# Order of the Vector engine's work inside a step of the pipelined attention, SSM-output and router loop

A Trainium2 kernel in raw Bass, reviewed for correctness before it was run.

## The reference

~~~python
import math
import jax, jax.numpy as jnp
from jax import lax
import numpy as np
D_MODEL = 1024
BATCH = 1
SEQ = 512
DEPTH = 1
GRID_W = 64
HEAD_DIM = 64
ATTN_WIDTH = D_MODEL // 2
N_ATTN_HEADS = ATTN_WIDTH // HEAD_DIM
N_KV_HEADS = N_ATTN_HEADS // 4
KV_WIDTH = N_KV_HEADS * HEAD_DIM
SSM_WIDTH = D_MODEL // 2
SSM_HEAD_DIM = 64
SSM_HEADS = SSM_WIDTH // SSM_HEAD_DIM
SSM_GROUPS = 2
SSM_STATE = 128
SSM_CHUNK = 128
CONV_K = 5
XBC_WIDTH = SSM_WIDTH + 2 * SSM_GROUPS * SSM_STATE
D_MIX = ATTN_WIDTH + SSM_WIDTH
IN_SPLITS = (ATTN_WIDTH,
             ATTN_WIDTH + KV_WIDTH,
             ATTN_WIDTH + 2 * KV_WIDTH,
             ATTN_WIDTH + 2 * KV_WIDTH + SSM_WIDTH,
             ATTN_WIDTH + 2 * KV_WIDTH + SSM_WIDTH + XBC_WIDTH)
IN_WIDTH = IN_SPLITS[-1] + 2 * SSM_HEADS
Q_BLOCK = 128
ROPE_THETA = 10000.0
ROPE_AXIS_DIM = HEAD_DIM // 2
N_EXPERTS = 32
TOP_K = 4
D_EXPERT = D_MODEL
SWIGLU_LIMIT = 7.0
SWIGLU_ALPHA = 1.702
MOE_BLOCK = 128
EPS = 1e-6
kernel_name = "hymba_ssd_axial_gqa_moe_encoder"
def rms_norm(x, gain):
    xf = x.astype(jnp.float32)
    y = xf * lax.rsqrt(jnp.mean(xf * xf, axis=-1, keepdims=True) + EPS)
    return (y * gain.astype(jnp.float32)).astype(x.dtype)
def axial_rope_tables(seq_len):
    rows = seq_len // GRID_W
    row = jnp.repeat(jnp.arange(rows, dtype=jnp.float32), GRID_W)
    col = jnp.tile(jnp.arange(GRID_W, dtype=jnp.float32), rows)
    inv_freq = ROPE_THETA ** (-jnp.arange(0, ROPE_AXIS_DIM, 2, dtype=jnp.float32) / ROPE_AXIS_DIM)
    ang_r = row[:, None] * inv_freq
    ang_c = col[:, None] * inv_freq
    return jnp.cos(ang_r), jnp.sin(ang_r), jnp.cos(ang_c), jnp.sin(ang_c)
def rope_1d(x, cos, sin):
    x1, x2 = jnp.split(x, 2, axis=-1)
    c = cos[:, None, :].astype(x.dtype)
    s = sin[:, None, :].astype(x.dtype)
    return jnp.concatenate([x1 * c - x2 * s, x2 * c + x1 * s], axis=-1)
def axial_rope(x, tables):
    cr, sr, cc, sc = tables
    return jnp.concatenate([rope_1d(x[..., :ROPE_AXIS_DIM], cr, sr),
                            rope_1d(x[..., ROPE_AXIS_DIM:], cc, sc)], axis=-1)
def block_attention(q, k, v):
    b, l, h, d = q.shape
    g = h // N_KV_HEADS
    nb = l // Q_BLOCK
    scale = 1.0 / math.sqrt(d)
    qb = q.reshape(b, nb, Q_BLOCK, N_KV_HEADS, g, d).transpose(1, 0, 2, 3, 4, 5)
    def one_block(qi):
        s = jnp.einsum('bqkgd,bskd->bkgqs', qi, k).astype(jnp.float32) * scale
        p = jax.nn.softmax(s, axis=-1).astype(v.dtype)
        return jnp.einsum('bkgqs,bskd->bqkgd', p, v)
    o = lax.map(one_block, qb)
    return o.transpose(1, 0, 2, 3, 4, 5).reshape(b, l, h * d)
def ssd_chunked(x, dt, a, bm, cm):
    b, l, h, p = x.shape
    n = bm.shape[-1]
    c = l // SSM_CHUNK
    x = x.reshape(b, c, SSM_CHUNK, h, p)
    dt = dt.reshape(b, c, SSM_CHUNK, h)
    bm = bm.reshape(b, c, SSM_CHUNK, h, n)
    cm = cm.reshape(b, c, SSM_CHUNK, h, n)
    a_cum = jnp.cumsum(jnp.moveaxis(dt * a, 2, -1), axis=-1)
    xdt = x * dt[..., None]
    seg = a_cum[..., :, None] - a_cum[..., None, :]
    tri = jnp.tril(jnp.ones((SSM_CHUNK, SSM_CHUNK), dtype=bool))
    decay = jnp.exp(jnp.where(tri, seg, -jnp.inf))
    cb = jnp.einsum('bcqhn,bcshn->bchqs', cm, bm)
    y_diag = jnp.einsum('bchqs,bcshp->bcqhp', cb * decay, xdt)
    decay_to_end = jnp.exp(a_cum[..., -1:] - a_cum)
    states = jnp.einsum('bcshn,bchs,bcshp->bchpn', bm, decay_to_end, xdt)
    chunk_decay = jnp.exp(a_cum[..., -1])
    def step(carry, inp):
        st, dec = inp
        return carry * dec[..., None, None] + st, carry
    init = jnp.zeros((b, h, p, n), jnp.float32)
    _, prev = lax.scan(step, init, (jnp.moveaxis(states, 1, 0), jnp.moveaxis(chunk_decay, 1, 0)))
    prev = jnp.moveaxis(prev, 0, 1)
    y_off = jnp.einsum('bcqhn,bchpn,bchq->bcqhp', cm, prev, jnp.exp(a_cum))
    return (y_diag + y_off).reshape(b, l, h, p)
def ssm_branch(z, xbc, dt_raw, conv_w, conv_b, dt_bias, a_log, d_skip, norm_gain):
    b, l, _ = xbc.shape
    f32 = jnp.float32
    xbc = lax.conv_general_dilated(xbc, conv_w[:, None, :].astype(xbc.dtype), window_strides=(1,),
                                   padding=[(CONV_K // 2, CONV_K // 2)],
                                   dimension_numbers=('NWC', 'WIO', 'NWC'),
                                   feature_group_count=XBC_WIDTH) + conv_b
    xbc = jax.nn.silu(xbc)
    xs, bm, cm = jnp.split(xbc, [SSM_WIDTH, SSM_WIDTH + SSM_GROUPS * SSM_STATE], axis=-1)
    rep = SSM_HEADS // SSM_GROUPS
    xs = xs.reshape(b, l, SSM_HEADS, SSM_HEAD_DIM).astype(f32)
    bm = jnp.repeat(bm.reshape(b, l, SSM_GROUPS, SSM_STATE).astype(f32), rep, axis=2)
    cm = jnp.repeat(cm.reshape(b, l, SSM_GROUPS, SSM_STATE).astype(f32), rep, axis=2)
    dt = jax.nn.softplus(dt_raw.astype(f32).reshape(b, l, 2, SSM_HEADS) + dt_bias.astype(f32))
    a = -jnp.exp(a_log.astype(f32))
    y_fwd = ssd_chunked(xs, dt[:, :, 0], a[0], bm, cm)
    flip = lambda t: jnp.flip(t, axis=1)
    y_bwd = flip(ssd_chunked(flip(xs), flip(dt[:, :, 1]), a[1], flip(bm), flip(cm)))
    y = y_fwd + y_bwd + xs * d_skip.astype(f32)[:, None]
    y = y.reshape(b, l, SSM_WIDTH) * jax.nn.silu(z.astype(f32))
    y = rms_norm(y.reshape(b, l, SSM_GROUPS, SSM_WIDTH // SSM_GROUPS),
                 norm_gain.reshape(SSM_GROUPS, SSM_WIDTH // SSM_GROUPS))
    return y.reshape(b, l, SSM_WIDTH).astype(z.dtype)
def moe_ffn(h, w_router, b_router, w_gate, b_gate, w_up, b_up, w_down, b_down):
    b, l, d = h.shape
    t = h.reshape(-1, d)
    n_tok = t.shape[0]
    logits = (t @ w_router + b_router).astype(jnp.float32)
    top_val, top_idx = lax.top_k(logits, TOP_K)
    top_w = jax.nn.softmax(top_val, axis=-1)
    n_assign = n_tok * TOP_K
    flat_e = top_idx.reshape(-1)
    flat_tok = jnp.repeat(jnp.arange(n_tok, dtype=jnp.int32), TOP_K)
    flat_w = top_w.reshape(-1)
    counts = jnp.bincount(flat_e, length=N_EXPERTS)
    padded = (counts + MOE_BLOCK - 1) // MOE_BLOCK * MOE_BLOCK
    pad_end = jnp.cumsum(padded)
    pad_start = pad_end - padded
    start = jnp.cumsum(counts) - counts
    order = jnp.argsort(flat_e)
    sorted_e = flat_e[order]
    dest = pad_start[sorted_e] + jnp.arange(n_assign) - start[sorted_e]
    n_rows = n_assign + N_EXPERTS * MOE_BLOCK
    row_tok = jnp.zeros((n_rows,), jnp.int32).at[dest].set(flat_tok[order])
    row_w = jnp.zeros((n_rows,), jnp.float32).at[dest].set(flat_w[order])
    n_blocks = n_rows // MOE_BLOCK
    block_e = jnp.minimum(jnp.searchsorted(pad_end, jnp.arange(n_blocks) * MOE_BLOCK, side='right'),
                          N_EXPERTS - 1)
    xs = t[row_tok].reshape(n_blocks, MOE_BLOCK, d)
    def expert_block(args):
        xb, e = args
        g = xb @ w_gate[e] + b_gate[e]
        u = xb @ w_up[e] + b_up[e]
        g = jnp.minimum(g, SWIGLU_LIMIT)
        u = jnp.clip(u, -SWIGLU_LIMIT, SWIGLU_LIMIT)
        act = g * jax.nn.sigmoid(SWIGLU_ALPHA * g) * (u + 1.0)
        return act @ w_down[e] + b_down[e]
    ys = lax.map(expert_block, (xs, block_e)).reshape(n_rows, d)
    out = jnp.zeros_like(t).at[row_tok].add(ys * row_w[:, None].astype(t.dtype))
    return out.reshape(b, l, d)
def setup_inputs(seed: int = 0) -> dict:
    key = jax.random.key(seed)
    ks = jax.random.split(key, 24)
    f32 = jnp.float32
    nrm = lambda k, shape, s: jax.random.normal(k, shape, f32) * s
    gain = lambda k, shape: 1.0 + 0.02 * jax.random.normal(k, shape, f32)
    dt0 = jnp.exp(jax.random.uniform(ks[7], (DEPTH, 2, SSM_HEADS), f32) * (math.log(0.1) - math.log(0.001)) + math.log(0.001))
    return {
        "x": nrm(ks[0], (BATCH, SEQ, D_MODEL), 1.0),
        "norm_mix": gain(ks[1], (DEPTH, D_MODEL)),
        "w_in": nrm(ks[2], (DEPTH, D_MODEL, IN_WIDTH), D_MODEL ** -0.5),
        "q_norm": gain(ks[3], (DEPTH, HEAD_DIM)),
        "k_norm": gain(ks[4], (DEPTH, HEAD_DIM)),
        "conv_w": nrm(ks[5], (DEPTH, CONV_K, XBC_WIDTH), CONV_K ** -0.5),
        "conv_b": nrm(ks[6], (DEPTH, XBC_WIDTH), 0.02),
        "dt_bias": dt0 + jnp.log(-jnp.expm1(-dt0)),
        "a_log": jnp.log(jax.random.uniform(ks[8], (DEPTH, 2, SSM_HEADS), f32, 1.0, 16.0)),
        "d_skip": gain(ks[9], (DEPTH, SSM_HEADS)),
        "ssm_norm": gain(ks[10], (DEPTH, SSM_WIDTH)),
        "attn_norm": gain(ks[11], (DEPTH, ATTN_WIDTH)),
        "w_out": nrm(ks[12], (DEPTH, D_MIX, D_MODEL), D_MIX ** -0.5),
        "norm_ffn": gain(ks[13], (DEPTH, D_MODEL)),
        "w_router": nrm(ks[14], (DEPTH, D_MODEL, N_EXPERTS), D_MODEL ** -0.5),
        "b_router": nrm(ks[15], (DEPTH, N_EXPERTS), 0.01),
        "w_gate": nrm(ks[16], (DEPTH, N_EXPERTS, D_MODEL, D_EXPERT), D_MODEL ** -0.5),
        "b_gate": nrm(ks[17], (DEPTH, N_EXPERTS, D_EXPERT), 0.01),
        "w_up": nrm(ks[18], (DEPTH, N_EXPERTS, D_MODEL, D_EXPERT), D_MODEL ** -0.5),
        "b_up": nrm(ks[19], (DEPTH, N_EXPERTS, D_EXPERT), 0.01),
        "w_down": nrm(ks[20], (DEPTH, N_EXPERTS, D_EXPERT, D_MODEL), D_EXPERT ** -0.5),
        "b_down": nrm(ks[21], (DEPTH, N_EXPERTS, D_MODEL), 0.01),
    }
def reference(x, norm_mix, w_in, q_norm, k_norm, conv_w, conv_b, dt_bias, a_log, d_skip,
              ssm_norm, attn_norm, w_out, norm_ffn, w_router, b_router, w_gate, b_gate,
              w_up, b_up, w_down, b_down):
    b, l, _ = x.shape
    rope = axial_rope_tables(l)
    for i in range(DEPTH):
        hn = rms_norm(x, norm_mix[i])
        proj = hn @ w_in[i]
        q, k, v, z, xbc, dt_raw = jnp.split(proj, IN_SPLITS, axis=-1)
        q = axial_rope(rms_norm(q.reshape(b, l, N_ATTN_HEADS, HEAD_DIM), q_norm[i]), rope)
        k = axial_rope(rms_norm(k.reshape(b, l, N_KV_HEADS, HEAD_DIM), k_norm[i]), rope)
        v = v.reshape(b, l, N_KV_HEADS, HEAD_DIM)
        attn = rms_norm(block_attention(q, k, v), attn_norm[i])
        ssm = ssm_branch(z, xbc, dt_raw, conv_w[i], conv_b[i], dt_bias[i], a_log[i],
                         d_skip[i], ssm_norm[i])
        x = x + jnp.concatenate([attn, ssm], axis=-1) @ w_out[i]
        x = x + moe_ffn(rms_norm(x, norm_ffn[i]), w_router[i], b_router[i], w_gate[i], b_gate[i],
                        w_up[i], b_up[i], w_down[i], b_down[i])
    return x
_drawn_inputs = setup_inputs
def setup_inputs(seed=0):
    import zlib
    import numpy as np
    out = dict(_drawn_inputs(seed))
    spreads = {}
    factors = {'d_skip': 13.317, 'b_router': 2.782, 'b_gate': 8.0, 'b_up': 24.381, 'b_down': 8.0}
    for name, (base, spread) in spreads.items():
        noise = np.random.default_rng([zlib.crc32(name.encode()), seed]).standard_normal(out[name].shape)
        drawn = base * np.exp(spread * noise) if base else spread * noise
        out[name] = __import__('jax').numpy.asarray(drawn.astype(out[name].dtype))
    for name, factor in factors.items():
        out[name] = (out[name] * factor).astype(out[name].dtype)
    return out
~~~

## The kernel before

This version deadlocked:

~~~text
DeadlockException: Deadlock detected!
simulate(): machine quiescent with 24 timeline(s) still parked — deadlock:
  core 0 I-1793: parked on SemWait { wait: SyncWait { sync_type: semaphore, id: 100, ant_name: Some("psum_full0"), wait_mode: sem_ge_imm, wait_value: Some(19), wait_reg: None }, receive_overhead_ns: 8 }
  core 0 I-2673: parked on SemWait { wait: SyncWait { sync_type: semaphore, id: 103, ant_name: Some("psum_full3"), wait_mode: sem_ge_imm, wait_value: Some(17), wait_reg: None }, receive_overhead_ns: 8 }
  core 0 I-2675: parked on DeviceAcquire { device: Engine { engine: Activation, component: WAIT_STAGE }, role: OTHER, parts: DeviceParts { mask: 65535, mode: 0 } }
  core 0 I-2677: parked on DeviceAcquire { device: Engine { engine: Activation, component: WAIT_STAGE }, role: OTHER, parts: DeviceParts { mask: 65535, mode: 0 } }
  core 0 I-2679: parked on DeviceAcquire { device: Engine { engine: Activation, component: WAIT_STAGE }, role: OTHER, parts: DeviceParts { mask: 65535, mode: 0 } }
  core 0 I-2681: parked on DeviceAcquire { device: Engine { engine: Activation, component: WAIT_STAGE }, role: OTHER, parts: DeviceParts { mask: 65535, mode: 0 } }
  core 0 I-2683: parked on DeviceAcquire { device: Engine { engine: Activation, component: WAIT_STAGE }, role: OTHER, parts: DeviceParts { mask: 65535, mode: 0 } }
  core 0 I-2685: parked on DeviceAcquire { device: Engine { engine: Activation, component: WAIT_STAGE }, role: OTHER, parts: DeviceParts { mask: 65535, mode: 0 } }
[cut]
~~~

Parts that the change does not touch are left out, as marked.

~~~python
import concourse.bass as bass
from concourse import mybir
from collections import namedtuple
from contextlib import ExitStack
import numpy as np
F32 = mybir.dt.float32
F32R = mybir.dt.float32r
I32 = mybir.dt.int32
U32 = mybir.dt.uint32
ALU = mybir.AluOpType
ACT = mybir.ActivationFunctionType
AX = mybir.AxisListType
P = 128
SEQ, DM = 512, 1024
NT = SEQ // P
KT = DM // P
HD = 64
NH, NKV = 8, 2
SH, SG, SN = 8, 2, 128
HPG = SH // SG
AW = NH * HD
KVW = NKV * HD
SW = SH * HD
GW = SW // SG
XBC = SW + 2 * SG * SN
CONV = 5
# ... lines 27 to 29 left out
INW = DT0 + 2 * SH
CT = XBC // P
NE, TOPK = 32, 4
DE = DM
EPS = 1e-6
LIMIT, ALPHA = 7.0, 1.702
GRID_W = 64
IW = 52
KP = 2
PIECES = KT // KP
NRING = 17
SLOT = 4096
NQ = 4
QW = DM // NQ
TOK = 32
MAX_GROUPS = 4
MAX_OVER = NE + SEQ * TOPK // P
GROUP = 16
FAR = 8192.0
RANK_GROUPS = [3, 3] + [5] * 2 + [4] * 3 + [3] * 7 + [2] * 15 + [1] * 3
FIXED = 2
PACE = 2.65
# ... lines 52 to 60 left out
RANK_AT = positions()
GROUPS_AT = [RANK_GROUPS[r] for r in RANK_AT]
# ... lines 63 to 71 left out
VISITS, AT = visits()
NV = len(VISITS)
OVER_TABLE = ("o", None, 0)
# ... lines 75 to 107 left out
TURNING = turning_uses()
UNITS = product_units()
STREAM = weight_stream()
SETS = 3
RING_AT = (0, 1, 12, 13, 16, 4, 5, 6, 7, 8, 2, 14, 15, 10, 11, 3, 9)
OVER_USES = [("d", 0), ("r", 0), ("x", 0), ("x", 1), ("a", 0), ("a", 1)]
C_LE, C_GE, C_GT, C_LT, C_ID, C_ONE, C_IOTA = (n * P for n in range(7))
C_REP = 7 * P
C_GM = C_REP + P
C_EPS = C_GM + MAX_GROUPS
C_ROW = C_EPS + 1
C_Q4 = C_ROW + 1
C_QB = C_Q4 + 1
C_RK = C_QB + 1
C_CAP = C_RK + 1
C_KCOL = C_CAP + 1
C_KROW = C_KCOL + 1
C_TOK = C_KROW + NE
C_FOLD = C_TOK + NT
C_COS = C_FOLD + 2 * SH
C_SIN = C_COS + NT * HD
C_END = C_SIN + NT * HD
# ... lines 130 to 161 left out
def units():
# ... lines 163 to 172 left out
    for s in range(STEPS):
        if s < NPAIR:
            u += [f"s{s}a", f"s{s}b"]
        if 1 <= s <= NPAIR:
            u += [f"p{s - 1}a", f"p{s - 1}b"]
        if turn_at(s, RS, 4) is not None:
            u += [f"rs{turn_at(s, RS, 4)}"]
        if turn_at(s, TS, 2) is not None:
            u += [f"ts{turn_at(s, TS, 2)}"]
        if turn_at(s, YO, 2) is not None:
            i = turn_at(s, YO, 2)
            u += [f"yf{i}"] * (i > 0) + [f"yb{i}"] * (i < NT - 1)
        if turn_at(s, OS, 2) is not None:
            u += [f"os{turn_at(s, OS, 2)}{h}" for h in "ab"]
        for first, names in ((OP, ("an{}", "op{}a", "op{}b", "th{}a")), (TH, ("th{}b",)), (LG, ("lg{}",))):
            if turn_at(s, first, 4) is not None:
                t = turn_at(s, first, 4)
                for name in names:
# ... lines 191 to 194 left out
CHANNELS = (6, 7, 4, 5, 0, 1, 2, 3)
NPAIR = NT * NH // 2
YO, TS, OS = 1, 3, 5
RS, OP, TH, LG = 5, 6, 7, 8
STEPS = LG + 4 * (NT - 1) + 1
# ... lines 200 to 202 left out
def hybrid_layer(nc, d, out, hn):
    ctx = ExitStack()
    with ctx:
        def sem(name):
            return ctx.enter_context(nc.semaphore(name))
        big = ctx.enter_context(nc.sbuf_tensor("ring", [P, 8 * SLOT], F32))
        ring, rows = big[:, 0:6 * SLOT], big[:, 6 * SLOT:8 * SLOT]
        REST = 20440
        rest = ctx.enter_context(nc.sbuf_tensor("rest", [P, REST], F32))
# ... lines 212 to 232 left out
        NPAR = 8 + 8 + CONV * CT + 4 + 4 + 8
        pcol = take(NPAR)
        pc_mix, pc_cb, pc_cw = pcol[:, 0:8], pcol[:, 8:16], pcol[:, 16:16 + CONV * CT]
        pc_att, pc_ssm, pc_ffn = pcol[:, 56:60], pcol[:, 60:64], pcol[:, 64:72]
        hTm = cut(rows[:, 0:SLOT], KT, SEQ)
        xsb_w = rows[:, SLOT:2 * SLOT]
# ... lines 239 to 265 left out
        QKW = (NH + NKV) * HD
# ... lines 267 to 274 left out
        rsT, sqT = (xc_w[:, n * 512:n * 512 + 512] for n in (2, 3))
        mixsT = [cut(xc_w[:, n * 512:n * 512 + 512], SH // 2, P) for n in (4, 5)]
        ssq = take(NT); rstd = take(NT)
        dt_w = take(4 * NT * 16)
# ... lines 279 to 332 left out
        pair = [ctx.enter_context(nc.psum_tensor(f"pair{n}", [P, 1024], F32)) for n in range(4)]
        bank = [pair[n // 2][:, n % 2 * 512:n % 2 * 512 + 512] for n in range(8)]
        RINGB = 7
# ... lines 336 to 340 left out
        def wait_full(eng, u):
            turn, b = where[u]
            eng.wait_ge(psum_full[b], turn + 1)
            return bank[b]
        def freed(ins, u):
            ins.then_inc(psum_free[where[u][1]], 1)
        def wait_taken(eng, u):
# ... lines 348 to 394 left out
        def bc(row, n=P):
            return row.partition_broadcast(n)
        def over(ap, k):
            return ap.unsqueeze(2).to_broadcast([P, ap.shape[1], k])
        def times(ap, k):
            return ap.unsqueeze(1).to_broadcast([P, k, ap.shape[1]])
        WEIGHTS = ("w_gate", "w_up", "w_down")
        def piece_source(m, e, r):
            return d[WEIGHTS[m]][0, e].rearrange("(r p k) n -> r p k n", p=P, k=KP)[r]
        BIASES = ("b_gate", "b_up", "b_down")
# ... lines 405 to 429 left out
        def at_least(eng, sem_, n):
            if not (isinstance(n, int) and n <= 0):
                eng.wait_ge(sem_, n)
        def turn_bank(b):
# ... lines 434 to 458 left out
        def turned_rows(vi):
            return hT_b[0] if vi.j is None else hT_x if vi.off else hT_b[vi.j % 2]
        def sg_rows(vi):
            return sg_x if vi.off else sg_b
        def before_same_kind(vi):
            if vi.j is None or vi.n == 0:
                return None
            return next((w for w in every_visit[vi.n - 1::-1] if (w.off > 0) == (vi.off > 0)), None)
        def before_turned(vi):
            if vi.j is None:
                return None
            if vi.off:
# ... lines 471 to 490 left out
        def _(sp):
# ... lines 492 to 547 left out
            store_normed(1)
            wait_full(sp, f"os{NT - 1}b")
            for n in (8, 9):
                load(n, STREAM[n][1])
# ... lines 552 to 568 left out
            for n in range(NRING, len(STREAM)):
                m, j, r = STREAM[n]
                if j not in held:
                    if j == FIXED:
                        sp.wait_ge(s_tab, 1)
# ... lines 574 to 590 left out
        def _(pool):
# ... lines 592 to 594 left out
            for c in range(NT):
                for di, mask in enumerate((c_gt, c_lt)):
                    for g in range(SG):
# ... lines 598 to 602 left out
                        nc.gpsimd.tensor_tensor(
                            out=sm[k % 2], in0=times(mask, HPG),
                            in1=over(da[:, c, di * SH + g * HPG:di * SH + (g + 1) * HPG], P),
                            op=ALU.mult).then_inc(s_sm, 1)
                        k += 1
# ... lines 608 to 613 left out
            for c in range(NT):
                nc.gpsimd.tensor_tensor(out=cut(xs[:, c, :], SH, HD), in0=cut(xs[:, c, :], SH, HD), in1=over(dsk, HD),
                                        op=ALU.mult).then_inc(s_skip, 1)
            for c in range(NT):
# ... lines 618 to 622 left out
            pool.wait_ge(s_wr, 16)
            nc.gpsimd.tensor_tensor(out=wr, in0=wr, in1=over(pc_ffn, NE), op=ALU.mult).then_inc(s_wrg, 1)
            wait_full(pool, f"yf{NT - 1}")
            wait_full(pool, f"os{NT - 1}b")
            nc.gpsimd.memset(xc_w[:, 2 * DM:4 * DM], 0.0).then_inc(s_zero, 1)
            pool.wait_ge(s_zero, 1)
            pool.wait_ge(s_of, NPAIR)
            p = nc.gpsimd
            p.tensor_copy(payload[:, :, :, 0], over(tok_c, NE)).then_inc(s_pay, 1)
            pool.wait_ge(s_hst, 16 * NT)
            def gather(vi):
                pool.wait_ge(s_idx, vi.n + 1)
                if back := before(vi, 2):
                    wait_turned(pool, back.turns["x", 1])
                if not isinstance(vi.n, int):
                    pool.sem_inc(s_moves, 1)
                c = vi.G * TOK
# ... lines 640 to 643 left out
            def scatter(vi):
                pool.wait_ge(s_y, vi.n + 1)
                at_least(pool, s_scat, vi.scattered * 16)
                if not isinstance(vi.n, int):
                    pool.sem_inc(s_moves, 1)
                for g in range(vi.G):
# ... lines 650 to 682 left out
        def _(act):
# ... lines 684 to 691 left out
            LN_AND_EXP = "natural_log_exp_and_others"
# ... lines 693 to 709 left out
            for n, ch in enumerate(CHANNELS):
                if n >= 2:
                    act.wait_ge(s_conv, n - 1)
                ps = wait_full(act, f"xb{ch}")
                freed(nc.scalar.activation(xpad[:, n % 2, 2:2 + SEQ], ps[:, :], ACT.Copy), f"xb{ch}")
                if n:
                    conv_sigmoid(n - 1)
            conv_sigmoid(CT - 1)
            def copy_out(u, dst, n=512):
                ps = wait_full(act, u)
                src = ps[:, 0:n]
                if len(dst.shape) == 3:
                    src = cut(src, dst.shape[1], dst.shape[2])
                freed(nc.scalar.activation(dst, src, ACT.Copy), u)
            def take_qkv(t):
                act.wait_ge(s_qss, 1)
# ... lines 726 to 729 left out
                link(nc.scalar.activation(qk[:, AW:QKW], ps[:, 0:KVW], ACT.Copy))
                freed(nc.scalar.activation(vs[:, t, :], ps[:, KVW:2 * KVW], ACT.Copy), f"kv{t}")
                wait_taken(act, f"q{t}")
                nc.scalar.activation(qk2, qk, ACT.Square).then_inc(s_qsq, 1)
# ... lines 734 to 739 left out
            def decays(c):
                if c == NT:
                    return
                for di in "fb":
                    for g in range(SG):
# ... lines 745 to 750 left out
                        ps = wait_full(act, copy_exp)
                        freed(nc.scalar.activation(eseg[k % 2], cut(ps[:, :], HPG, P), ACT.Exp), copy_exp)
                        seg[0] += 1
            nc.scalar.preload_act_table_set(LN_AND_EXP)
            take_qkv(0)
            take_qkv(1)
            for c in range(NT):
                ps = wait_full(act, f"cs{c}")
                freed(nc.scalar.activation(ex[:, c, :], ps[:, 0:48], ACT.Exp), f"cs{c}")
            take_heads(0)
            for c in range(NT):
# ... lines 762 to 784 left out
            for s in range(STEPS):
                if turn_at(s, OP, 4) is not None:
                    i = turn_at(s, OP, 4)
                    act.wait_ge(s_ofree, i + 1)
# ... lines 789 to 791 left out
                if s < NPAIR:
# ... lines 793 to 795 left out
                    for h in range(2):
                        ps = wait_full(act, f"s{s}{'ab'[h]}")
                        head = s % 4 * 2 + h
                        freed(nc.scalar.activation(probs[s % 2 * 2 + h], ps[:, :], ACT.Exp, scale=HD ** -0.5,
                                                   bias=nb[s % 2][:, h:h + 1],
                                                   accum_out=sums[:, s // 4 % 2, head:head + 1]), f"s{s}{'ab'[h]}")
                if 1 <= s <= NPAIR:
# ... lines 803 to 805 left out
                    ps = wait_full(act, f"p{n}a")
                    freed(nc.scalar.activation(probsT[n % 2 * 2], cut(ps[:, :], NT, P), ACT.Copy), f"p{n}a")
                if turn_at(s, RS, 4) is not None:
                    i = turn_at(s, RS, 4)
                    if i:
                        act.wait_ge(s_ofree, i)
                    copy_out(f"rs{i}", rsT)
                if turn_at(s, YO + 1, 2) is not None:
                    i = turn_at(s, YO + 1, 2)
                    act.wait_ge(s_ys, i + 1)
# ... lines 816 to 819 left out
                    rms(nrs[:, 1, i * SG:(i + 1) * SG], nss[:, 1, i * SG:(i + 1) * SG], GW).then_inc(s_yn, 1)
                if turn_at(s, OP, 4) is not None:
                    t = turn_at(s, OP, 4)
                    ps = wait_full(act, f"an{t}")
                    freed(nc.scalar.activation(nrs[:, 0, t:t + 1], ps[:, 0:1], ACT.Ln, scale=1.0 / AW, bias=eps_c), f"an{t}")
                    wait_taken(act, f"an{t}")
                    nc.scalar.activation(nrs[:, 0, t:t + 1], nrs[:, 0, t:t + 1], ACT.Exp, scale=-0.5).then_inc(s_an, 1)
# ... lines 827 to 896 left out
        def _(dve):
# ... lines 898 to 907 left out
            ps = wait_full(dve, "par")
            freed(v.tensor_copy(pcol, ps[:, 0:NPAR]), "par")
            wait_taken(dve, "par")
            for t in range(NT + 1):
# ... lines 912 to 917 left out
                if t:
                    for h in range(2):
                        u = f"xT{t - 1}{'ab'[h]}"
                        ps = wait_full(dve, u)
                        freed(tt(hTm[:, 4 * h:4 * h + 4, (t - 1) * P:t * P], cut(ps[:, :], 4, P),
                                 over(pc_mix[:, 4 * h:4 * h + 4], P)), u)
            dve.wait_ge(s_rows, 16 * 6)
            v.tensor_copy(cut(gains[:, 0:AW], NH, HD), times(qk[:, 0:HD], NH))
            v.tensor_copy(cut(gains[:, AW:AW + KVW], NKV, HD), times(qk[:, HD:2 * HD], NKV)).then_inc(s_qss, 1)
            ps = wait_full(dve, "dt")
            freed(v.tensor_copy(dtT, ps[:, :]), "dt")
            ps = wait_full(dve, "dtr")
            freed(tt(dtr, cut(ps[:, 0:NT * 16], NT, 16), times(dtb, NT), ALU.add), "dtr")
            wait_taken(dve, "dtr")
            v.scalar_tensor_tensor(out=dta, in0=dtr, scalar=-1.0, in1=dtr, op0=ALU.mult,
# ... lines 933 to 957 left out
            def rotate(t):
                dve.wait_ge(s_qsq, t + 1)
                v.tensor_reduce(out=qss, in_=cut(qk2, 10, HD), axis=AX.X, op=ALU.add).then_inc(s_qss, 1)
                dve.wait_ge(s_qrs, t + 1)
                link(tt(cut(qk, 10, HD), cut(qk, 10, HD), over(qrs, HD)))
                link(tt(qk, qk, gains))
                link(tt(cut(qk2, 10, HD), cut(qk, 10, HD), times(cos_t[:, t, :], 10)))
# ... lines 965 to 970 left out
                        ins = tt(cut(qk3, 10, HD)[:, :, o:o + 16], cut(qk, 10, HD)[:, :, i_:i_ + 16],
                                 times(sin_t[:, t, o:o + 16], 10))
                link(ins)
                k3, k2 = (cut(b[:, AW:QKW], NKV, HD).unsqueeze(2).to_broadcast([P, NKV, 2, HD]) for b in (qk3, qk2))
                v.tensor_tensor(out=kd, in0=k3, in1=k2, op=ALU.add)
                tt(qk3[:, 0:AW], qk3[:, 0:AW], qk2[:, 0:AW], ALU.add).then_inc(s_rot, 1)
            def by_head(ap):
                return cut(ap, SH, HD)
            seg = [0]
            def chunk(c):
                if c:
                    dve.wait_ge(s_g, 4 * c)
                ps = wait_full(dve, f"cb{c}")
                tt(cut(cbm[:, 0, :], SG, P), cut(ps[:, 0:SG * P], SG, P), times(c_le, SG))
                freed(tt(cut(cbm[:, 1, :], SG, P), cut(ps[:, 0:SG * P], SG, P), times(c_ge, SG)), f"cb{c}")
                wait_taken(dve, f"tx{c}")
                if c == 1:
                    wait_full(dve, f"z{NT - 1}")
                elif c >= 2:
                    wait_full(dve, f"{'sf' if c == 2 else 'sb'}{c - 2}")
                else:
                    wait_taken(dve, f"cs{NT - 1}")
                xdtf, xdtb, xwf, xwb = xd[c % 2]
                link(tt(by_head(xdtf), by_head(xs[:, c, :]), over(dtv[:, c, 0:SH], HD)))
                link(tt(by_head(xdtb), by_head(xs[:, c, :]), over(dtv[:, c, SH:2 * SH], HD)))
                tt(by_head(xwf), by_head(xdtf), over(ex[:, c, 16:24], HD))
                tt(by_head(xwb), by_head(xdtb), over(ex[:, c, 24:32], HD)).then_inc(s_xdt, 1)
                wait_taken(dve, f"cb{c}")
                for di in range(2):
                    for g in range(SG):
                        k = seg[0]
                        wait_taken(dve, f"sg{c}{'fb'[di]}{g}")
                        if c >= 2 and k % 4 == 0:
                            wait_full(dve, f"yd{c - 2}")
                        tt(gdec[c % 2][k % 4], eseg[k % 2], times(cbm[:, di, g * P:(g + 1) * P], HPG)).then_inc(s_g, 1)
                        seg[0] += 1
            def states(c):
                if c < NT - 1:
                    ps = wait_full(dve, f"sf{c}")
                    if c == 0:
                        wait_full(dve, f"z{NT - 1}")
                        freed(v.tensor_copy(prevf[1], ps[:, :]), "sf0")
                        wait_taken(dve, "sf0")
                    else:
                        link(tt(by_head(prevf[c + 1]), by_head(prevf[c]), over(ex[:, c, 32:40], HD)))
                        freed(tt(prevf[c + 1], ps[:, :], prevf[c + 1], ALU.add), f"sf{c}")
                        wait_taken(dve, f"sf{c}")
                if c:
                    ps = wait_full(dve, f"sb{c}")
                    freed(v.tensor_copy(prevb[c - 1], ps[:, :]), f"sb{c}")
                    wait_taken(dve, f"sb{c}")
            rotate(0)
            rotate(1)
            rotate(2)
            rotate(3)
            chunk(0)
            for c in range(NT):
                if c < NT - 1:
                    chunk(c + 1)
                states(c)
            def carry_back():
                link(tt(by_head(ytmp[0]), by_head(prevb[2]), over(ex[:, 2, 40:48], HD)))
                link(tt(prevb[1], prevb[1], ytmp[0], ALU.add))
                link(tt(by_head(ytmp[0]), by_head(prevb[1]), over(ex[:, 1, 40:48], HD)))
                tt(prevb[0], prevb[0], ytmp[0], ALU.add).then_inc(s_prev, 1)
                dve.wait_ge(s_prev, 1)
            def combine(i):
                dve.wait_ge(s_y0, i + 1)
                total = ydsb[:, i, :]
                for name, col, has in (("yf", 0, i > 0), ("yb", 8, i < NT - 1)):
                    if has:
                        ps = wait_full(dve, f"{name}{i}")
                        freed(tt(by_head(ytmp[1]), by_head(ps[:, :]), over(ex[:, i, col:col + 8], HD)), f"{name}{i}")
                        wait_taken(dve, f"{name}{i}")
                        link(tt(ytmp[0], total, ytmp[1], ALU.add))
                        total = ytmp[0]
                dve.wait_ge(s_zg, i + 1)
                if i >= 2:
                    wait_full(dve, f"ts{i - 2}")
                else:
                    wait_full(dve, f"tk{NT - 1}")
                tt(mixs[i % 2], ytmp[0], zs[:, i, :]).then_inc(s_ys, 1)
            def choose(t):
                link(v.tensor_copy(ixf[:, t, :], ix8[:, t, :].bitcast(U32)))
                link(tt(chosen[:, t, :, :], times(iota[:, 0:NE], TOPK), over(ixf[:, t, 0:TOPK], NE), ALU.is_equal))
                v.tensor_reduce(out=msk[:, t, :], in_=chosen[:, t, :, :].rearrange("p k e -> p e k"), axis=AX.X,
                                op=ALU.add).then_inc(s_cnt, 1)
            def weigh(t):
                dve.wait_ge(s_rte, t + 1)
                link(v.reciprocal(wrec[:, t:t + 1], wsum[:, t:t + 1]))
                link(v.tensor_scalar(out=ws[:, t, :], in0=ws[:, t, :], scalar1=wrec[:, t:t + 1], scalar2=None,
                                     op0=ALU.mult))
                link(tt(weighed[:, t, :, :], chosen[:, t, :, :], over(ws[:, t, :], NE)))
                link(v.tensor_reduce(out=payload[:, t, :, 1], in_=weighed[:, t, :, :].rearrange("p k e -> p e k"),
                                     axis=AX.X, op=ALU.add))
            def place(out, before_, mask):
                return v.scalar_tensor_tensor(out=out, in0=cut(before_, out.shape[1], NE), scalar=1.0, in1=mask,
                                              op0=ALU.add, op1=ALU.mult)
            def onehot_tiles(vi, e, tiles):
                c = vi.G * TOK
                buf = cut((onehot_x if vi.off else onehot)[:, 0:NT * c], NT, c)
                for t in tiles:
                    v.tensor_scalar(out=buf[:, t, :], in0=iota[:, 0:c], scalar1=vi.off + 1.0,
                                    scalar2=posm[:, t, bass.ds(e, 1)], op0=ALU.add, op1=ALU.is_equal)
            for s in range(STEPS):
                if s < NPAIR:
                    if s >= 2:
                        wait_taken(dve, f"s{s - 2}b")
                    for h in range(2):
                        ps = wait_full(dve, f"s{s}{'ab'[h]}")
                        ins = v.reduce_max(nb[s % 2][:, h:h + 1], ps[:, :], AX.X)
                    link(ins)
                    v.tensor_scalar(out=nb[s % 2], in0=nb[s % 2], scalar1=-HD ** -0.5, scalar2=None,
                                    op0=ALU.mult).then_inc(s_nb, 1)
                if 1 <= s <= NPAIR:
                    n = s - 1
                    if n >= 2:
                        dve.wait_ge(s_of, n - 1)
                    ps = wait_full(dve, f"p{n}b")
                    freed(v.tensor_copy(probsT[n % 2 * 2 + 1], cut(ps[:, :], NT, P)), f"p{n}b")
                if s == 0:
                    carry_back()
                if turn_at(s, RS - 1, 4) is not None:
                    i = turn_at(s, RS - 1, 4)
                    wait_taken(dve, f"s{4 * i + 3}b")
                    if i:
                        wait_full(dve, f"an{i - 1}")
                    else:
                        dve.wait_ge(s_zg, NT)
                    v.reciprocal(by_head(sqT), over(sums[:, i % 2, :], HD)).then_inc(s_rs, 1)
                if s == NPAIR:
                    for c in range(NT - 1):
                        choose(c)
                if turn_at(s, RS, 4) is not None:
                    i = turn_at(s, RS, 4)
                    wait_taken(dve, f"rs{i}")
                    dve.wait_ge(s_of, 4 * i + 4)
                    if i >= 2:
                        wait_full(dve, f"op{i - 2}b")
                    tt(mixaT[i % 2], cut(bank[7][:, :], NH // 2, P), cut(rsT, NH // 2, P)).then_inc(s_ofree, 1)
                if turn_at(s, TS, 2) is not None:
                    i = turn_at(s, TS, 2)
                    dve.wait_ge(s_yn, i + 1)
                    tt(cut(mixs[i % 2], SG, GW), cut(mixs[i % 2], SG, GW), over(nrs[:, 1, i * SG:(i + 1) * SG], GW)
                       ).then_inc(s_mixs, 1)
                if turn_at(s, YO, 2) is not None:
                    combine(turn_at(s, YO, 2))
                if turn_at(s, TS + 1, 2) is not None:
                    i = turn_at(s, TS + 1, 2)
                    ps = wait_full(dve, f"ts{i}")
                    if i >= 2:
                        wait_full(dve, f"os{i - 2}b")
                    freed(tt(mixsT[i % 2], cut(ps[:, :], 4, P), over(pc_ssm, P)), f"ts{i}")
                if turn_at(s, OS, 2) is not None:
                    t = turn_at(s, OS, 2)
                    dve.wait_ge(s_xr[t], 16)
                    for h in range(2):
                        u = f"os{t}{'ab'[h]}"
                        ps = wait_full(dve, u)
                        part = x1[:, t, h * 512:h * 512 + 512]
                        freed(tt(part, ps[:, :], part, ALU.add), u)
                if turn_at(s, OP, 4) is not None:
                    t = turn_at(s, OP, 4)
                    if t == NT - 1:
                        ps = wait_full(dve, "cue")
                        freed(place(posm[:, 0:t, :], ps[:, 0:t * NE], msk[:, 0:t, :]), "cue")
                        wait_taken(dve, "cue")
                        onehot_tiles(visit_at[0][0], 0, range(t))
                    dve.wait_ge(s_an, t + 1)
                    for h in range(2):
                        wait_taken(dve, f"os{t}{'ab'[h]}")
                        u = f"op{t}{'ab'[h]}"
                        ps = wait_full(dve, u)
                        part = x1[:, t, h * 512:h * 512 + 512]
                        freed(v.scalar_tensor_tensor(out=part, in0=ps[:, :], scalar=nrs[:, 0, t:t + 1], in1=part,
                                                     op0=ALU.mult, op1=ALU.add), u)
                if turn_at(s, TH, 4) is not None:
                    t = turn_at(s, TH, 4)
                    ps = wait_full(dve, f"th{t}b")
                    freed(v.tensor_copy(hrT[:, 4:8, :], cut(ps[:, :], 4, P)), f"th{t}b")
                    dve.wait_ge(s_x1n, t + 1)
                    if t == 0:
                        dve.wait_ge(s_gffn, 16)
                    v.scalar_tensor_tensor(out=hrw, in0=x1[:, t, :], scalar=nrs[:, 2, t:t + 1], in1=gffn,
                                           op0=ALU.mult, op1=ALU.mult).then_inc(s_h, 1)
                if turn_at(s, LG, 4) is not None:
                    t = turn_at(s, LG, 4)
                    if t == NT - 1:
                        for c in range(t):
                            weigh(c)
                    ps = wait_full(dve, f"lg{t}")
                    freed(v.scalar_tensor_tensor(out=lg[:, t, :], in0=ps[:, 0:NE], scalar=nrs[:, 2, t:t + 1], in1=brow,
                                                 op0=ALU.mult, op1=ALU.add), f"lg{t}")
                    wait_taken(dve, f"lg{t}")
                    link(v.max(m8[:, t, :], lg[:, t, :]))
                    v.tensor_scalar(out=nmx[:, t:t + 1], in0=m8[:, t, 0:1], scalar1=-1.0, scalar2=None,
                                    op0=ALU.mult).then_inc(s_rt, 1)
                    link(v.max_index(ix8[:, t, :].bitcast(U32), m8[:, t, :], lg[:, t, :]))
            choose(NT - 1)
            weigh(NT - 1)
            ps = wait_full(dve, "cum")
            freed(place(posm[:, NT - 1:NT, :], ps[:, 0:NE], msk[:, NT - 1:NT, :]), "cum")
            wait_taken(dve, "cum")
            def onehots(vi, e, tiles=range(NT)):
                if vi.n:
                    if back := next((w for w in every_visit[vi.n - 1::-1] if (w.off > 0) == (vi.off > 0)), None):
                        wait_turned(dve, back.turns["d", 0])
                onehot_tiles(vi, e, tiles)
                v.tensor_copy(pay[vi.b], payload[:, :, bass.ds(e, 1), :].rearrange("p a b c -> p a (b c)")).then_inc(s_oh, 1)
            def index(vi):
                c = vi.G * TOK
                use = vi.turns["d", 0]
                ps = wait_turned(dve, use)
                at_least(dve, s_gath[vi.b], vi.gathers * 16)
                v.tensor_scalar(out=idx_g[vi.b][0:c, :].bitcast(I32), in0=ps[0:c, 0:1], scalar1=FAR, scalar2=None,
                                op0=ALU.add).then_inc(s_idx, 1)
                v.tensor_tensor(out=dmask[vi.b][0:c, 0:vi.G, :],
                                in0=ps[0:c, 0:2].unsqueeze(1).to_broadcast([c, vi.G, 2]),
                                in1=gm_c[0:c, 0:vi.G].unsqueeze(2).to_broadcast([c, vi.G, 2]),
                                op=ALU.mult).then_inc(s_tfree[use[1]], 1)
            def places(vi):
                use = vi.turns["r", 0]
                ps = cut(wait_turned(dve, use)[:, 0:2 * vi.G], vi.G, 2)
                if isinstance(vi.n, int):
                    at_least(dve, s_scat, 16 * scattered[max(vi.n - 7, 0)])
                v.tensor_scalar(out=sidx[vi.ring][:, 0:vi.G].bitcast(I32), in0=ps[:, :, 0], scalar1=float(NQ),
                                scalar2=q4_c, op0=ALU.mult, op1=ALU.add)
                v.tensor_copy(wv[vi.ring][:, 0:vi.G], ps[:, :, 1]).then_inc(s_tfree[use[1]], 1)
            def by_group(ap, vi):
                return cut(ap[:, 0:vi.G * QW], vi.G, QW)
            def plus_bias(vi, dst, m):
                turn, n = vi.units[m]
                ps = wait_unit(dve, vi.units[m])
                tt(by_group(dst, vi), by_group(ps, vi), times(bias_x[:, m * QW:(m + 1) * QW], vi.G),
                   ALU.add).then_inc(s_ufree[n], 1)
            def gate(vi, lk):
                at_least(dve, s_sg, vi.n)
                plus_bias(vi, gb, 0)
                wait_unit_taken(dve, vi.units[0])
                w = vi.G * QW
                v.tensor_scalar(out=gb[:, 0:w], in0=gb[:, 0:w], scalar1=LIMIT, scalar2=None,
                                op0=ALU.min).then_inc(s_sgin, 1)
            def gated(vi, lk):
                dve.wait_ge(s_sg, vi.n + 1)
                w = vi.G * QW
                lk(tt(sg_rows(vi)[:, 0:w], sg_rows(vi)[:, 0:w], gb[:, 0:w]))
            def up(vi, lk):
                if back := before(vi, 2):
                    wait_turned(dve, back.turns["a", last_part(back)])
                ub, w = ub_b[vi.b], vi.G * QW
                plus_bias(vi, ub, 1)
                wait_unit_taken(dve, vi.units[1])
                lk(v.tensor_scalar(out=ub[:, 0:w], in0=ub[:, 0:w], scalar1=LIMIT, scalar2=-LIMIT, op0=ALU.min,
                                   op1=ALU.max))
                v.scalar_tensor_tensor(out=ub[:, 0:w], in0=ub[:, 0:w], scalar=1.0, in1=sg_rows(vi)[:, 0:w], op0=ALU.add,
                                       op1=ALU.mult).then_inc(s_act_, 1)
            def down(vi):
                at_least(dve, s_scat, 16 * (vi.scattered if vi.j is None else scattered[max(vi.n - 1, 0)]))
                plus_bias(vi, yrow_b[vi.b], 2)
            def biases(j, a, b, lk):
# ... lines 1231 to 1235 left out
            ps = wait_full(dve, "cnt")
            freed(v.tensor_copy(cnt, ps[:, 0:NE]), "cnt")
            wait_taken(dve, "cnt")
            link(v.scalar_tensor_tensor(out=key, in0=cnt, scalar=float(NE), in1=krow_c, op0=ALU.mult, op1=ALU.add))
            ps = wait_full(dve, "cnc")
            freed(v.scalar_tensor_tensor(out=icol[0:NE, 0:1], in0=ps[0:NE, 0:1], scalar=float(NE), in1=kcol_c[0:NE, :],
                                         op0=ALU.mult, op1=ALU.add), "cnc")
            wait_taken(dve, "cnc")
            v.tensor_scalar(out=less[0:NE, :], in0=key[0:NE, :], scalar1=icol[0:NE, 0:1], scalar2=None,
                            op0=ALU.is_lt).then_inc(s_key, 1)
            ps = wait_full(dve, "rnk")
            freed(v.tensor_scalar(out=here, in0=ps[:, 0:NE], scalar1=rk_c, scalar2=None, op0=ALU.is_equal), "rnk")
            wait_taken(dve, "rnk")
            link(v.scalar_tensor_tensor(out=itm, in0=here, scalar=1.0, in1=iota[:, 0:NE], op0=ALU.mult, op1=ALU.mult,
# ... lines 1250 to 1256 left out
            v.tensor_copy(expert_i.bitcast(I32), ps[:, 0:NE]).then_inc(s_tab, 1)
            freed(v.tensor_copy(cape, ps[:, NE:2 * NE]), "prm")
            wait_taken(dve, "prm")
            dve.wait_ge(s_tab, 1)
# ... lines 1261 to 1320 left out
            LINKS = 2
# ... lines 1322 to 1346 left out
        def _(pe):
            T = nc.tensor
# ... lines 1349 to 1390 left out
            def project(u, t, a, b, src=None, w=None):
                src, w = (hTm, w_in) if src is None else (src, w)
                ps = begin(u)
                for k in range(KT):
# ... lines 1395 to 1504 left out
            for s in range(STEPS):
# ... lines 1506 to 1512 left out
                if 1 <= s <= NPAIR:
                    for h in range(2):
                        wait_taken(pe, f"s{s - 1}{'ab'[h]}")
                        transposes(f"p{s - 1}{'ab'[h]}",
                                   [probs[(s - 1) % 2 * 2 + h][:, n * P:(n + 1) * P] for n in range(NT)])
                if turn_at(s, RS, 4) is not None:
                    i = turn_at(s, RS, 4)
                    pe.wait_ge(s_rs, i + 1)
# ... lines 1521 to 1524 left out
                if 2 <= s <= NPAIR + 1:
                    attend(s - 2)
                if turn_at(s, TS, 2) is not None:
                    i = turn_at(s, TS, 2)
                    pe.wait_ge(s_mixs, i + 1)
                    transposes(f"ts{i}", [mixs[i % 2][:, n * P:(n + 1) * P] for n in range(4)])
                if turn_at(s, YO, 2) is not None:
                    c = turn_at(s, YO, 2)
                    pe.wait_ge(s_prev, 1)
                    for name, prev, has in (("yf", prevf, c > 0), ("yb", prevb, c < NT - 1)):
                        if has:
# ... lines 1536 to 1539 left out
                            end(last, f"{name}{c}")
                if turn_at(s, OS, 2) is not None:
                    t = turn_at(s, OS, 2)
                    wait_taken(pe, f"ts{t}")
                    pe.wait_ge(s_wos, 16)
                    for h in range(2):
                        out_half(f"os{t}{'ab'[h]}", mixsT[t % 2], w_out_s, h)
                if turn_at(s, OP, 4) is not None:
                    t = turn_at(s, OP, 4)
                    pe.wait_ge(s_ofree, t + 1)
# ... lines 1550 to 1557 left out
                    out_half(f"op{t}b", mixaT[t % 2], w_out_a, 1, {3: first_rows})
                if turn_at(s, TH, 4) is not None:
                    t = turn_at(s, TH, 4)
                    wait_taken(pe, f"op{t}b")
                    transposes(f"th{t}b", [x1[:, t, n * P:(n + 1) * P] for n in range(4, 8)])
                if turn_at(s, LG, 4) is not None:
                    t = turn_at(s, LG, 4)
                    wait_taken(pe, f"th{t}a")
# ... lines 1566 to 1720 left out
INPUTS = ["x", "norm_mix", "w_in", "q_norm", "k_norm", "conv_w", "conv_b", "dt_bias", "a_log", "d_skip",
          "ssm_norm", "attn_norm", "w_out", "norm_ffn", "w_router", "b_router", "w_gate", "b_gate",
          "w_up", "b_up", "w_down", "b_down"]
def kernel(**inputs):
# ... lines 1725 to 1731 left out
    for name, a in arrays.items():
        d[name[3:]] = nc.dram_tensor(name, a.shape, mybir.dt.from_np(a.dtype), kind="ExternalInput").ap()
    out = nc.dram_tensor("out", (1, SEQ, DM), F32, kind="ExternalOutput").ap()
    hn = nc.dram_tensor("normed_rows", (SEQ, DM), F32, kind="Internal").ap()
# ... lines 1736 to 1739 left out
~~~

## The change

The previous version hung in the step loop. The Vector engine waited for the second half of the transposed probabilities, while the Tensor engine could not start the first half because its ring bank still held a transposed SSM tile. The change moves the evacuation of `ts{i}` into `mixsT` to the head of its step. The bank is then handed back before the Vector engine waits for anything the Tensor engine issues in that step. The arithmetic and every semaphore count stay as they were.

~~~diff
--- before.py
+++ after.py
@@ -1072,8 +1072,14 @@
                 for t in tiles:
                     v.tensor_scalar(out=buf[:, t, :], in0=iota[:, 0:c], scalar1=vi.off + 1.0,
                                     scalar2=posm[:, t, bass.ds(e, 1)], op0=ALU.add, op1=ALU.is_equal)
             for s in range(STEPS):
+                if turn_at(s, TS + 1, 2) is not None:
+                    i = turn_at(s, TS + 1, 2)
+                    ps = wait_full(dve, f"ts{i}")
+                    if i >= 2:
+                        wait_full(dve, f"os{i - 2}b")
+                    freed(tt(mixsT[i % 2], cut(ps[:, :], 4, P), over(pc_ssm, P)), f"ts{i}")
                 if s < NPAIR:
                     if s >= 2:
                         wait_taken(dve, f"s{s - 2}b")
                     for h in range(2):
@@ -1114,14 +1120,8 @@
                     tt(cut(mixs[i % 2], SG, GW), cut(mixs[i % 2], SG, GW), over(nrs[:, 1, i * SG:(i + 1) * SG], GW)
                        ).then_inc(s_mixs, 1)
                 if turn_at(s, YO, 2) is not None:
                     combine(turn_at(s, YO, 2))
-                if turn_at(s, TS + 1, 2) is not None:
-                    i = turn_at(s, TS + 1, 2)
-                    ps = wait_full(dve, f"ts{i}")
-                    if i >= 2:
-                        wait_full(dve, f"os{i - 2}b")
-                    freed(tt(mixsT[i % 2], cut(ps[:, :], 4, P), over(pc_ssm, P)), f"ts{i}")
                 if turn_at(s, OS, 2) is not None:
                     t = turn_at(s, OS, 2)
                     dve.wait_ge(s_xr[t], 16)
                     for h in range(2):
~~~

## The check

The check is the build for the chip, then a run in the instruction-level simulator with its race detector on. The run must end, and the outputs must be finite and agree with the reference within bounds. The ways it can end:

A. it passes
B. a data race: two accesses to the same memory (SBUF, PSUM or DRAM) that nothing orders, a PSUM bank conflict among them
C. a semaphore race: a wait that different increments can meet, or an increment or clear that is not ordered with a wait and can change what the wait sees
D. deadlock or hang: instructions wait on each other for ever, whether the build finds the cycle, the simulator stops, or the run times out
E. NaN or inf turns up in an output or on the way
F. wrong values: finite, but they differ from the reference by more than the check allows
G. a read of memory that was never written or still holds another tile's data, or an access out of bounds
H. the build refuses the kernel: no space, an operand or instruction that the hardware rules do not allow, or a check of the builder such as low-precision accumulation
I. the chip stops the program with an error

## The review, before the run

**The old hang.** The seven-bank ring and the unit list explain it. Counting units from the start of the step loop, s5 ends with `rs0`=26, `ts1`=27, `yf2`=28, `yb2`=29, `os0a`=30, `os0b`=31. Then come `s6a`=32, `s6b`=33, `p5a`=34, and later `yf3`=45. The two reported waits (bank 3 turn 17, bank 0 turn 19) are ring units 115 and 126, eleven apart. That matches ACT waiting for `p5a` and Pool waiting for `yf3`. `p5a` needs the bank of unit 27, `ts1`, but the old DVE order waited for `p5b` at s=6 before it freed `ts1`.

**The same count with the new order.**
- `p5a` (34) needs `ts1`, now freed at the head of s=6. Before that DVE needs only units up to `os0b` (31) and `s_mixs`, which it raises itself in s=5.
- `p7a` (51) needs `ts2` (44), freed at the head of s=8. Step 7 ends with `th0b` (48), so no cycle.
- `an1` (66) needs `ts3` (59), freed at the head of s=10.
- `s5a` (22) needs `ts0` (15), freed at the head of s=4.
- The other pairs seven apart are freed early enough: `os2a`←`lg0`, `s9b`←`th0b`, `p6b`←`an0`, `s13a`←`os3b`. ACT's consumer of `th{t}a` and the producer of `s_x1n` are not shown.

**`mixsT`.** The write still waits for `ts{i}` and, for i≥2, `os{i-2}b`; the PE read is behind `wait_taken(pe, f"ts{t}")`. For i=0 the write now precedes `dve.wait_ge(s_zg, NT)` in s=4. That wait sits in the `sqT` branch, and `mixsT` lies in other slices of `xc_w`. The full wait on `ts0` covers earlier PE readers. A small race risk remains because the owners of `xc_w` are not all shown.

**`attend` and bank 7.** `s_of >= 4*i+4` at s=5+4i meets `attend(4i+3)`, issued by PE in the same step. `s_ofree` is raised before `attend(4i+4)` one step later. Safe.

**Semaphores.** The move keeps one `freed` per `ts` unit, and ring turns on each bank remain serial. Safe.

**Router steps, the place that deserves the least trust.** `NPAIR = NT * NH // 2` is 16. `RS, OP, TH, LG = 5, 6, 7, 8`, so the logits of tiles 0 to 3 are handled at s=8, 12, 16, 20; `STEPS = LG + 4 * (NT - 1) + 1` = 21 agrees. Inside a DVE step, `if s == NPAIR: for c in range(NT - 1): choose(c)` stands before `if turn_at(s, LG, 4)`.

At s=16 `choose(2)` therefore runs before the `lg2` block. Its first instruction reads `ix8[:, t, :].bitcast(U32)` for t=2. The only visible writer of that slice is `v.max_index(ix8[:, t, :].bitcast(U32), ...)`, at the end of the same step. `choose(2)` is never repeated; after the loop only `choose(NT - 1)` runs.

The read takes unwritten or stale bytes as unsigned integers, so no NaN has to appear. NaN fill becomes a very large integer, and `is_equal` against `iota[:, 0:NE]` gives zeros. `chosen[:, 2]` and `msk[:, 2]` are then empty. `place` gives `posm[:, 2]` = 0, and `weigh(2)` multiplies by the empty `chosen`.

Tokens 256 to 383 would lose their MoE contribution, and the expert counts would be short by 512 assignments. All engines presumably read the same table, so the expert loops should still end. The same-engine read is wrapped in `link`, whose wait comes before the later write, so the race detector has nothing to report. `b_up` and `b_down` are scaled up, so the missing term should be far outside any bound.

The old version stopped at s=6 and never reached this point.

**Chances.** A 0.06, B 0.04, C 0.01, D 0.14, E 0.03, F 0.64, G 0.06, H 0.01, I 0.01.

Forecast: F

## The result

The version read memory that it had not written, or went out of bounds.

~~~text
RuntimeError: Attempt to read data for sbuf tensor rest (id: 7) accessed memory that's uninitialized
~~~

## The repair

A later version passed the same check. Against the failing version:

~~~diff
--- before.py
+++ after.py
@@ -1098,19 +1098,19 @@
                     carry_back()
                 if turn_at(s, RS - 1, 4) is not None:
                     i = turn_at(s, RS - 1, 4)
                     wait_taken(dve, f"s{4 * i + 3}b")
                     if i:
                         wait_full(dve, f"an{i - 1}")
                     else:
                         dve.wait_ge(s_zg, NT)
                     v.reciprocal(by_head(sqT), over(sums[:, i % 2, :], HD)).then_inc(s_rs, 1)
-                if s == NPAIR:
+                if s == LG + 4 * (NT - 2) + 1:
                     for c in range(NT - 1):
                         choose(c)
                 if turn_at(s, RS, 4) is not None:
                     i = turn_at(s, RS, 4)
                     wait_taken(dve, f"rs{i}")
                     dve.wait_ge(s_of, 4 * i + 4)
                     if i >= 2:
                         wait_full(dve, f"op{i - 2}b")
                     tt(mixaT[i % 2], cut(bank[7][:, :], NH // 2, P), cut(rsT, NH // 2, P)).then_inc(s_ofree, 1)
~~~

## Why

The fault is the place of one block in the Vector engine's step loop. It stands in lines that the change did not touch:

`if s == NPAIR:`
`for c in range(NT - 1):`
`choose(c)`

`NPAIR = NT * NH // 2` is 4 * 8 // 2 = 16, and `range(NT - 1)` is tiles 0, 1 and 2. The first instruction of `choose(t)` is `link(v.tensor_copy(ixf[:, t, :], ix8[:, t, :].bitcast(U32)))`. The one writer of `ix8` in the code shown is `link(v.max_index(ix8[:, t, :].bitcast(U32), m8[:, t, :], lg[:, t, :]))`, at the end of the block `if turn_at(s, LG, 4) is not None:`.

With `RS, OP, TH, LG = 5, 6, 7, 8`, that block runs for tiles 0, 1, 2 and 3 at s = 8, 12, 16 and 20. The loop length `STEPS = LG + 4 * (NT - 1) + 1` = 21 agrees with this.

At s = 16 both blocks fire, and `choose` comes first in the body:
- `choose(0)` and `choose(1)` find indices written at s = 8 and s = 12.
- `choose(2)` reads `ix8[:, 2, :]`.
- Only later in the same trip does the `LG` block write that slice.

The read is of bytes that nothing has written, and the simulator stops there: `Attempt to read data for sbuf tensor rest (id: 7) accessed memory that's uninitialized`. Both instructions are on the Vector engine in the wrong program order, so no semaphore could have put them right.

The diff under review did not create this. The earlier version deadlocked, and by the review's count its Vector engine stuck at s = 6, so it never reached s = 16. Moving the `ts{i}` block let the run go far enough to meet the older fault.

The repair changes one condition, to `if s == LG + 4 * (NT - 2) + 1:`. That is 8 + 8 + 1 = 17, the first trip after tile 2's `max_index` at s = 16. It is still before s = 18, where the `OP` block with `t == NT - 1` waits for `cue` and uses `msk[:, 0:t, :]`, and before s = 20, where `weigh(c)` reads `chosen`. The number of `choose` calls and of `s_cnt` increments stays the same.

This cures the fault: the indices exist before they are read, rather than the buffer being filled in advance. The other lines of the hunk are context. The moved `ts{i}` block is still present in the version that passed, so it did not cause this failure.

The message names only the tensor `rest`, not the slice or the instruction. The lines that declare `ix8` are left out, so its place in `rest` is inferred. The one-line repair and the passing run tie the message to this read. What the outputs would have held had the read been allowed was not run.

## On a chip

On a chip the harm would probably be real: by the code, `choose(2)` would build tile 2's expert mask from whatever bytes lay in `ix8`, `weigh(2)` would use that mask for the weights, and nothing recomputes it later, so unless those bytes happened to be the right indices, 128 tokens would be routed wrongly or not at all. This rests on the code. What SBUF holds at that point on a chip, and so the exact wrong result, nothing shown settles.

## The review in hindsight

The review named the cause exactly: `choose(2)` at s = 16 reads `ix8[:, 2, :]` before the only visible `max_index` that writes it. It chose F all the same, and gave G 0.06.

The step that went wrong is "The read takes unwritten or stale bytes as unsigned integers, so no NaN has to appear." This takes the absence of a NaN to mean that the simulator lets the read through. The check objected to the read itself, although the bytes were taken as unsigned integers, and that comes before any output is compared.

The review wrote "unwritten or stale" and did not decide between the two. Whether another buffer had covered those bytes earlier depends on declarations that are left out. In the lines it had, though, the only writer came after the reader, so the first event to expect was a read of unwritten memory. The chain it worked out afterwards, with empty `chosen`, empty `msk` and 512 missing assignments, was never reached.

Its count for the moved block was sound: the run no longer hung where it had, and the version that passed keeps that block.

## What to carry to other kernels

When a change cures a deadlock, check the code after the old stopping point as if it were new, because the run that hung did not get there. In a software-pipelined loop, work out with numbers the trip in which each slice is written and the trip in which it is read. When both fall in the same trip, compare their order in the body and look for the wait that orders them. A read that comes before its only writer is best forecast as an uninitialised read first, even for integer data, and as wrong values only if the read is let through.
